# A change to a kernel

A Trainium2 kernel in raw Bass. Each change is traced through the code before it is run; then its result is given, and at the end why.

## The inputs

From the reference program:

~~~python
D_MODEL = 1024
BATCH = 1
SEQ = 256
DEPTH = 2
DEC_BATCH = 8
DEC_SEQ = 4
PAST_LEN = 2048
PAGE_SIZE = 128
MIX_WIDTH = D_MODEL
CONV_WIDTH = MIX_WIDTH // 2
CONV_K = 3
DN_HEADS = 4
DN_HEAD_DIM = (MIX_WIDTH - CONV_WIDTH) // DN_HEADS
DN_WIDTH = DN_HEADS * DN_HEAD_DIM
DN_CONV_K = 4
DN_CHUNK = 64
D_FF = 2816
N_EXPERTS = 8
TOP_K = 2
D_EXPERT = D_FF // 2
N_DENSE = (DEPTH + 1) // 2
N_MOE = DEPTH // 2
DEEPNORM_ALPHA = (2.0 * DEPTH) ** 0.25
DEEPNORM_BETA = (8.0 * DEPTH) ** -0.25
LN_EPS = 1e-5
RMS_EPS = 1e-6
OFF_CB = 0
OFF_CC = OFF_CB + CONV_WIDTH
OFF_CH = OFF_CC + CONV_WIDTH
OFF_QKV = OFF_CH + CONV_WIDTH
OFF_Z = OFF_QKV + 3 * DN_WIDTH
OFF_BETA = OFF_Z + DN_WIDTH
OFF_A = OFF_BETA + DN_HEADS
P_TOTAL = OFF_A + DN_HEADS
kernel_name = 'hymba_conv_gdn_deepnorm_adaln_step'
F32 = jnp.float32
_drawn_inputs = setup_inputs
def setup_inputs(seed: int = 0) -> dict:
    key = jax.random.key(seed)
    ks = jax.random.split(key, 32)
    nrm = jax.random.normal
    d = D_MODEL
    dt = jnp.exp(jax.random.uniform(ks[10], (DEPTH, DN_HEADS), F32, np.log(1e-3), np.log(1e-1)))
    return {
        'x_prompt': nrm(ks[0], (BATCH, SEQ, d), F32),
        'x_sample': nrm(ks[1], (DEC_BATCH, DEC_SEQ, d), F32),
        'state_conv': nrm(ks[2], (DEPTH, DEC_BATCH, CONV_K - 1, CONV_WIDTH), F32),
        'state_dn_conv': nrm(ks[3], (DEPTH, DEC_BATCH, DN_CONV_K - 1, 3 * DN_WIDTH), F32),
        'state_dn': 0.1 * nrm(ks[4], (DEPTH, DEC_BATCH, DN_HEADS, DN_HEAD_DIM, DN_HEAD_DIM), F32),
        'c_prompt': nrm(ks[5], (BATCH, d), F32),
        'c_sample': nrm(ks[6], (DEC_BATCH, d), F32),
        'w_in': nrm(ks[7], (DEPTH, d, P_TOTAL), F32) * d ** -0.5,
        'conv_w': nrm(ks[8], (DEPTH, CONV_K, CONV_WIDTH), F32) * CONV_K ** -0.5,
        'dn_conv_w': nrm(ks[9], (DEPTH, DN_CONV_K, 3 * DN_WIDTH), F32) * DN_CONV_K ** -0.5,
        'a_log': jnp.log(jax.random.uniform(ks[11], (DEPTH, DN_HEADS), F32, 1.0, 16.0)),
        'dt_bias': dt + jnp.log(-jnp.expm1(-dt)),
        'dn_norm_w': 1.0 + 0.02 * nrm(ks[12], (DEPTH, DN_HEAD_DIM), F32),
        'w_out': nrm(ks[13], (DEPTH, MIX_WIDTH, d), F32) * MIX_WIDTH ** -0.5 * DEEPNORM_BETA,
        'w_ada': nrm(ks[14], (DEPTH, d, 6 * d), F32) * d ** -0.5 * 0.2,
        'b_ada': 0.02 * nrm(ks[15], (DEPTH, 6 * d), F32),
        'ln_g': 1.0 + 0.02 * nrm(ks[16], (DEPTH, 2, d), F32),
        'ln_b': 0.02 * nrm(ks[17], (DEPTH, 2, d), F32),
        'w_ff_gate': nrm(ks[18], (N_DENSE, d, D_FF), F32) * d ** -0.5,
        'w_ff_up': nrm(ks[19], (N_DENSE, d, D_FF), F32) * d ** -0.5,
        'w_ff_down': nrm(ks[20], (N_DENSE, D_FF, d), F32) * D_FF ** -0.5 * DEEPNORM_BETA,
        'w_router': nrm(ks[21], (N_MOE, d, N_EXPERTS), F32) * d ** -0.5,
        'b_router': 0.01 * nrm(ks[22], (N_MOE, N_EXPERTS), F32),
        'w_exp_gate': nrm(ks[23], (N_MOE, N_EXPERTS, d, D_EXPERT), F32) * d ** -0.5,
        'w_exp_up': nrm(ks[24], (N_MOE, N_EXPERTS, d, D_EXPERT), F32) * d ** -0.5,
        'w_exp_down': nrm(ks[25], (N_MOE, N_EXPERTS, D_EXPERT, d), F32) * D_EXPERT ** -0.5 * DEEPNORM_BETA,
    }
def setup_inputs(seed=0):
    import zlib
    import numpy as np
    out = dict(_drawn_inputs(seed))
    spreads = {}
    factors = {'dn_norm_w': 7.359, 'b_router': 4.078}
    for name, (base, spread) in spreads.items():
        noise = np.random.default_rng([zlib.crc32(name.encode()), seed]).standard_normal(out[name].shape)
        drawn = base * np.exp(spread * noise) if base else spread * noise
        out[name] = jnp.asarray(drawn.astype(out[name].dtype))
    for name, factor in factors.items():
        out[name] = (out[name] * factor).astype(out[name].dtype)
    return out
~~~

## The kernel

This version passes the check below. Parts that the changes do not touch are left out, as marked.

~~~python
from contextlib import ExitStack
import concourse.bass as bass
from concourse import mybir
F32 = mybir.dt.float32
F32R = mybir.dt.float32r
ALU = mybir.AluOpType
ACT = mybir.ActivationFunctionType
AX_X = mybir.AxisListType.X
P = 128
D = 1024
KT = D // P
NP_ = 256
# ... lines 13 to 29 left out
NE = 8
DX = FF // 2
XT = DX // P
# ... lines 33 to 40 left out
RAW = 6
SPLIT = 2
W_IN = [('k', 8), ('k', 9), ('q', 6), ('q', 7), ('v', 10), ('v', 11),
# ... lines 44 to 49 left out
UNIT = 32
MOVING = 2 * N // UNIT - 1
NSLOT = (NE + MOVING) * UNIT
TT = 96
NTT = N // TT
SETS = 7
PER = P // UNIT
assert NE + MOVING == PER * (SETS - 1) + 1
WIDTH = [512, 512, 384]
RING = 3
XS = [(kind, c, k) for c in range(len(WIDTH)) for kind in ('gate', 'up') for k in range(KT)]
XS += [('down', h, k) for h in range(2) for k in range(XT)]
NX = len(XS)
LASTK = {'gate': KT - 1, 'up': KT - 1, 'down': XT - 1}
DOWN0 = XS.index(('down', 0, 0))
DOWN1 = XS.index(('down', 1, 0))
# ... lines 66 to 68 left out
def width(s):
    return WIDTH[XS[s][1]] if XS[s][0] != 'down' else 512
def set_of(j):
    return NE // PER + j // PER
def order(s):
    return [0, 1, 6, 2, 3, 4, 5] if s == NX - 1 else list(range(SETS))
def set_done(s, t):
    return SETS * s + order(s).index(t) + 1
# ... lines 77 to 90 stand in the diff
EARLY = 3
ACT_UG = [0, 1, 2, 3, 4, 6, 8, 10, 12, 14]
DVE_UG = [5, 7, 9, 11, 13, 15]
WIDE = (512, 512, P)
ROUTER_PE = ("logits_made", "logits_turned", "placed")
# ... lines 96 to 279 left out
STEPS = steps_of()
# ... lines 281 to 341 left out
        elif s[0] in ('pt', 'wo') and s[3] == 0:
# ... lines 343 to 351 left out
POS = positions()
# ... lines 353 to 392 left out
LOADS = []
# ... lines 394 to 405 left out
def slot_freed(slot):
    kind, v = LOADS[max(x for x in range(len(LOADS)) if x % RAW == slot)]
# ... lines 408 to 422 left out
def program(nc, ins, outs, steps=None):
    steps = STEPS if steps is None else steps
    with ExitStack() as ctx:
# ... lines 426 to 428 left out
        def S(name):
            if name not in sems:
                sems[name] = ctx.enter_context(nc.semaphore(name))
            return sems[name]
        bank = [ctx.enter_context(nc.psum_tensor(f"bank{i}", [P, 512], F32)) for i in range(8)]
        full = [S(f"bank_full{i}") for i in range(8)]
        read = [S(f"bank_read{i}") for i in range(8)]
# ... lines 436 to 450 left out
        ident = sb("ident", [P, P])
# ... lines 452 to 476 left out
        base = nc.sbuf_base
        base = (base + 63) // 64 * 64
# ... lines 479 to 578 left out
        def at_m(name, off, shape, dt=F32):
            n = 1
            for x in shape[1:]:
                n *= x
            assert mask_at + 4 * (off + n) <= limit, (name, mask_at + 4 * (off + n) - limit)
            return nc.alloc_sbuf_tensor_at(name, shape, dt, offset=mask_at + 4 * off)
# ... lines 585 to 590 left out
        SGX = nc.alloc_sbuf_tensor_at("SGX", [P, SETS - 1, 512], F32, offset=uh_at)
        SGU = nc.alloc_sbuf_tensor_at("SGU", [P, P], F32, offset=uh_at + 4 * (SETS - 1) * 512)
        ZO = nc.alloc_sbuf_tensor_at("ZO", [P, 3, D], F32, offset=uh_at)
        GT = nc.alloc_sbuf_tensor_at("GT", [P, 2, 512], F32, offset=uh_at + 4 * (3 * D + P))
        GTQ = nc.alloc_sbuf_tensor_at("GTQ", [P, 2, P], F32, offset=uh_at + 4 * (4 * D + P))
# ... lines 596 to 602 stand in the diff
        YH = at_m("YH", o, [P, SETS, 512], F32R)
        YL = at_m("YL", o + SETS * 512, [P, SETS, 512], F32R); o += 2 * SETS * 512
        assert KT * NSLOT <= 2 * SETS * 512
        ST = at_m("ST", o, [P, SETS, N], F32R); o += SETS * N
        GLB = at_m("GLB", o, [P, 2, D]); o += 2 * D
# ... lines 608 to 614 left out
        MASK4 = at_m("MASK4", o, [P, PER]); o += 8
# ... lines 616 to 620 left out
        IOTA = at_m("IOTA", o, [TT, NSLOT]); o += NSLOT
# ... lines 622 to 629 left out
        SAME = at_m("SAME", o, [P, UNIT])
# ... lines 631 to 634 left out
        FOURTH = at_m("FOURTH", o, [P, PER, UNIT])
# ... lines 636 to 646 left out
        GSEQ = at_m("GSEQ", o, [P, KT, NS]); o += KT * NS
        XID = at_m("XID", o, [TT, MOVING], mybir.dt.int32); o += MOVING + 7
        block = ctx.enter_context(nc.Block())
        def weights(s, j):
# ... lines 651 to 656 stand in the diff
            if v in ACT_UG:
                engine.wait_ge(S("ug_read_act"), ACT_UG.index(v) + 1)
            else:
                engine.wait_ge(S("ug_read_dve"), DVE_UG.index(v) + 1)
        def walk(fn):
            fills = [0] * 8
            for i, s in enumerate(steps):
# ... lines 664 to 673 left out
        def _(sp):
            owner = []
            def freed_by(kind):
                k, v = kind
# ... lines 678 to 680 left out
            def load(dst_cols, src, kind):
# ... lines 682 to 686 left out
                owner.append(kind)
            def step(s, i, base):
# ... lines 689 to 691 left out
                if k == 'start':
# ... lines 693 to 710 left out
                    with nc.allow_non_contiguous_dma("eight columns of w_in"):
# ... lines 712 to 763 left out
                elif k == 'moe':
                    w_of = {'gate': ins['w_exp_gate'], 'up': ins['w_exp_up'], 'down': ins['w_exp_down']}
                    for s_, (kind, c, k_) in enumerate(XS):
# ... lines 767 to 782 left out
                        if s_ in (RING + 1, RING + 2):
                            src = ins[('ln_g', 'ln_b')[s_ - RING - 1]][l, 1:2, :].rearrange("o (h q j) -> q o h j", h=2, q=PER)
                            for q in range(PER):
                                sp.dma_start(GLQ[UNIT * q:UNIT * q + UNIT, s_ - RING - 1, :].rearrange("p (h j) -> p h j", h=2),
                                             src[q].broadcast_to([UNIT, 2, P])).then_inc(S("p_loaded"), 16)
                    sp.wait_ge(S("y_done"), 3)
                    dst = outs[1].rearrange("s t (h q j) -> q (s t) h j", h=2, q=PER)
                    for q in range(PER):
                        sp.dma_start(dst[q], ZO[UNIT * q:UNIT * q + UNIT, 2, 0:2 * P].rearrange("p (h j) -> p h j", h=2)).then_inc(
                            S("y2_stored"), 16)
                    sp.wait_ge(S("y2_stored"), 16 * PER)
            walk(step)
        @block.gpsimd
        def _(pool):
# ... lines 797 to 870 left out
            for s_ in range(NX):
                for j in POOL_COPIES:
# ... lines 873 to 876 left out
                    pool.tensor_copy(weights(s_, NE + j).unsqueeze(1),
                                     XW[:, s_ % RING, bass.ds(unit[j], 1), 0:width(s_)]).then_inc(S("pool_copied"), 1)
        @block.tensor
        def _(pe):
# ... lines 881 to 921 left out
            def ada_half(l, c, n, half):
# ... lines 923 to 931 left out
                elif half == 1:
                    for d in (0, 2):
                        for x in range(2):
                            for y in range(2):
                                at, w_ = 32 * (2 * x + y), raw[:, (n + x) % RAW, (d + y) * 512:(d + y) * 512 + 512]
# ... lines 937 to 940 left out
            def step(s, i, base):
# ... lines 942 to 994 left out
                elif k == 'ba':
                    fill(base, 0)
                    slot = W_SLOT['pt', l, 0]
                    w_ = raw[:, slot, :].rearrange("p (k n) -> p k n", k=KT)
# ... lines 999 to 1033 left out
                elif k in ('pt', 'pa'):
# ... lines 1035 to 1041 left out
                    w_ = raw[:, slot, :].rearrange("p (k n) -> p k n", k=KT)
# ... lines 1043 to 1046 left out
                elif k == 'wo':
# ... lines 1048 to 1055 left out
                    elif t == 0:
                        wh = hi[half_of(x)][:, :].rearrange("p (k n) -> p k n", k=KT)
                        wl = lo[half_of(x)][:, :].rearrange("p (k n) -> p k n", k=KT)
                        for ds in [W_LOW[0:6]] + [(d,) for d in W_LOW[6:]]:
                            for y in range(2):
                                if y == 1 and ds[0] == W_LOW[0]:
                                    fill(base, 1)
                                for d in ds:
                                    if y == 0:
                                        pe.wait_ge(S("w_split"), KT * l + W_LOW.index(d) + 1)
# ... lines 1066 to 1083 left out
                elif k == 'gc':
# ... lines 1085 to 1091 left out
                    for b, u0, n_ in ((3, 0, 4), (6, 4, 4), (7, 8, 1)):
                        fill(base, b)
                        pe.matmul(bank[b][:, 0:n_ * P], ones[:, :], GU[:, u0:u0 + n_, :], start=True, stop=True).then_inc(full[b], 1)
# ... lines 1095 to 1143 left out
                elif k == 'X':
# ... lines 1145 to 1155 left out
                    else:
# ... lines 1157 to 1159 left out
                        for x, u in enumerate(us):
                            for to, up, down in corners(s[2]):
                                mm = pe.matmul(bank[GRP[s[3]][to]][down, x * s[2]:x * s[2] + s[2]], MT[up, u, down], Tm[up, u, up],
                                               start=True, stop=True)
                                if x == len(us) - 1:
                                    mm.then_inc(full[GRP[s[3]][to]], 1)
                elif k == 'Y' and s[2] >= 32:
                    us = GRP[s[3]][2]
                    for to in ((0, 1) if s[2] == 32 else (0,)):
                        pe.wait_ge(read[GRP[s[3]][to]], base[GRP[s[3]][to]])
# ... lines 1170 to 1202 left out
                elif k == 'c0':
# ... lines 1204 to 1216 left out
                    for x, m_ in enumerate((WM, QM)):
                        for q in range(NSEQ):
                            for h in range(H):
                                w_ = m_[:, h, :, :].rearrange("p q r -> p (q r)")[:, 32 * q:32 * q + 32]
# ... lines 1221 to 1232 left out
                elif k == 'c2':
# ... lines 1234 to 1246 left out
                    pe.matmul(bank[3][:, 0:P], WQ[:, 1, :], ident[:, :], start=False, stop=True).then_inc(full[3], 1)
# ... lines 1248 to 1338 left out
                elif k == 'moe':
# ... lines 1340 to 1375 left out
                    pe.wait_ge(S("router_dve"), ROUTER_DVE.index("sel_made") + 1)
# ... lines 1377 to 1386 left out
                    for h, b in ((0, 7), (1, 6)):
                        if b == 6:
                            pe.wait_ge(S("place_read"), 1)
                        for j in range(4):
                            who = mod[:, l, 5 * KT + 4 * h + j, 0:1].broadcast_to([P, P])
                            mm = pe.matmul(bank[b][:, j * P:j * P + P], who, ident[:, :], start=True, stop=True)
# ... lines 1393 to 1395 left out
                    for h in range(2):
                        for j in range(4):
                            mm = pe.matmul(bank[7][NS * j:NS * j + NS, h * P:h * P + P], GSEQ[:, 4 * h + j, :], ident[:, :],
# ... lines 1399 to 1434 left out
                    def set_waits(s_, t):
                        kind, c, k_ = XS[s_]
                        if t < NE // PER:
# ... lines 1438 to 1442 left out
                        if s_ == 0:
                            ug_read(pe, KT + UG_BANK.index(t))
                        if k_ == 0 and kind == 'up':
                            pe.wait_ge(S("gate_read"), SETS * c + t + 1)
                        elif s_ > 0 and k_ == 0 and kind == 'gate':
                            pe.wait_ge(S("up_read"), SETS * (c - 1) + t + 1)
                        elif k_ == 0 and c == 0 and kind == 'down':
                            pe.wait_ge(S("up_read"), SETS * 2 + t + 1)
                            pe.wait_ge(S("h_turned"), SETS * 2)
                        elif k_ == 0 and kind == 'down':
                            pe.wait_ge(S("yl_made"), t + 1)
                        if s_ == DOWN0 + KT and t == 0:
                            pe.wait_ge(S("h_turned"), SETS * 3)
# ... lines 1456 to 1470 stand in the diff
                            pe.wait_ge(S("share_made"), 1)
                        else:
                            pe.wait_ge(S("share_read"), t)
# ... lines 1474 to 1488 stand in the diff
                            if c < 2:
                                mm = pe.transpose(bank[7][:, j * P:j * P + P], xT[:, 4 * h + j, c * P:c * P + P], ident[:, :])
                            else:
                                mm = pe.matmul(bank[7][NS * j:NS * j + NS, 0:P], xT[:, 4 * h + j, NP_:N], ident[:, :], start=True, stop=True)
                        return mm
                    def scatter(b, c, t, ts):
                        for y, of in enumerate((YH, YL)):
                            for q in range(1 if c < 2 else PER):
                                to, st, w_ = (bank[b][:, :], ST[:, t, c * P:c * P + P], of[:, t, :]) if c < 2 else \
                                    (bank[b][NS * q:NS * q + NS, 0:P], ST[:, t, NP_:N].bitcast(F32),
                                     of[:, t, q * P:q * P + P].bitcast(F32))
                                mm = pe.matmul(to, st, w_, start=(t == ts[0] and y == 0), stop=(t == ts[-1] and y == 1))
# ... lines 1501 to 1506 left out
                    for s_ in range(NX):
                        for t in order(s_):
                            unit_set(s_, t)
                            if (s_, t) in AT7:
                                what, *of = AT7[s_, t]
# ... lines 1512 to 1523 stand in the diff
                                    mm = out(*of)
                                mm.then_inc(full[7], 1)
                    pe.wait_ge(read[7], base[7] + len(IN7))
                    for c in range(3):
                        for x, t in enumerate(order(NX - 1)):
# ... lines 1529 to 1537 left out
        def _(act):
# ... lines 1539 to 1556 left out
            def squares(d, n_):
                act.activation(XSQ[:, d:d + n_, :], xT[:, d:d + n_, :], ACT.Square).then_inc(S("x_squared"), 1)
# ... lines 1559 to 1566 left out
            def step(s, i, base):
# ... lines 1568 to 1570 left out
                if k == 'start':
                    act.wait_ge(S("c_loaded"), 32)
                    act.activation(CSI[:, :], CIN[:, :], ACT.Silu).then_inc(S("c_silu"), 1)
                    for d in range(1, KT, 2):
                        got(base, d)
                        act.copy(xT[:, d, :], bank[d][:, 0:N]).then_inc(read[d], 1)
# ... lines 1577 to 1580 left out
                elif k == 'ada':
                    if ada_ends(l, s[2]):
# ... lines 1583 to 1585 left out
                        act.copy(adas[:, :], bank[4][:, :]).then_inc(read[4], 1)
                elif k == 'nu':
# ... lines 1588 to 1590 left out
                    if which == 2:
                        act.wait_ge(full[7], base[7] + 1)
                        act.copy(IOTA[:, 0:P], bank[7][0:TT, P:2 * P]).then_inc(read[7], 1)
# ... lines 1594 to 1619 left out
                elif k == 'ba':
                    got(base, 7)
                    act.copy(pb[:, 0:N - NS], bank[7][:, 0:NP_])
                    act.copy(pb[:, NP_:NP_ + P].rearrange("p (h t) -> p h t", h=H), rep(bank[7][:, NP_:N], 1, H)).then_inc(read[7], 1)
# ... lines 1624 to 1640 left out
                elif k == 'ts':
                    j = THREE.index(s[1:])
                    n_ = next(p[0] for x, p in zip(STEPS, POS) if x == ('pt', *s[1:3], 0))
                    act.wait_ge(S(f"raw_full{n_ % RAW}"), 16 * (n_ // RAW + 1))
# ... lines 1645 to 1669 left out
                elif k == 'pt':
                    t = s[3]
                    b = t
                    if k == 'pt':
                        what, blk_ = W_IN[s[2]]
# ... lines 1675 to 1687 left out
                        elif what == 'c':
                            got(base, b)
                            act.wait_ge(read[t], base[t])
                            act.copy(CTM[:, t, :], bank[b][:, 0:N]).then_inc(read[b], 1)
# ... lines 1692 to 1725 left out
                elif k == 'st_out':
                    q = s[2]
                    got(base, 5)
                    act.copy(NST2[:, :] if q == 2 else NST[:, q * 512:q * 512 + 512], bank[5][0:27, :]).then_inc(read[5], 1)
# ... lines 1730 to 1747 left out
                elif k == 'mt':
                    for q, b in enumerate((2, 3, 6)):
                        got(base, b)
                        us = slice(4 * q, 4 * q + 4) if q < 2 else slice(8, 9)
                        w_ = (us.stop - us.start) * P
                        act.copy(MT[:, us, :], bank[b][:, 0:w_]).then_inc(read[b], 1)
                elif k == 'wt':
# ... lines 1755 to 1758 left out
                    act.copy(WM[:, :, :, 0:NT], bank[3][:, 0:P].rearrange("p (h q t) -> p h q t", h=H, q=NSEQ)).then_inc(read[3], 1)
                elif k == 'c0':
                    got(base, 7)
                    act.copy(OT[:, :, 0:P], bank[7][:, :].rearrange("p (h t) -> p h t", h=H)).then_inc(read[7], 1)
                elif k == 'c2':
                    got(base, 7)
                    act.copy(OT[:, :, P:NP_], bank[7][:, :].rearrange("p (h t) -> p h t", h=H)).then_inc(read[7], 1)
# ... lines 1766 to 1776 left out
                elif k == 'cs_out':
                    got(base, 6)
                    act.copy(NSC[:, :], bank[6][0:18, :]).then_inc(read[6], 1)
# ... lines 1780 to 1836 left out
                elif k == 'moe':
                    act.wait_ge(S("router_pe"), ROUTER_PE.index("logits_made") + 1)
                    act.copy(pb[:, 0:N], bank[6][:, 0:N]).then_inc(S("logits_copied"), 1)
                    def ut_hi(x):
                        act.wait_ge(S("ut_full"), x + 1)
                        v = slice(x // NTT * 512, x // NTT * 512 + 512)
                        act.copy(UTH[:, x % NTT, v], bank[x][0:TT, :]).then_inc(S("uth_made"), 1)
                    for x in range(3):
                        ut_hi(x)
                    act.wait_ge(S("router_dve"), ROUTER_DVE.index("logits_shifted") + 1)
# ... lines 1847 to 1849 left out
                    for x, (to, src) in enumerate(((GT[:, 0, :], bank[7][:, :]), (GT[:, 1, :], bank[6][:, :]),
                                                   (GTQ[:, :, :], bank[7][:, 0:2 * P].rearrange("p (h j) -> p h j", h=2)))):
                        act.wait_ge(S("rows_full"), x + 1)
                        act.copy(to, src).then_inc(S("rows_read"), 1)
                    act.wait_ge(S("nst_stored"), 64 * DEPTH)
                    unit = {}
                    def copy(s_, j):
                        act.copy(weights(s_, NE + j).unsqueeze(1),
                                 XW[:, s_ % RING, bass.ds(unit[j], 1), 0:width(s_)]).then_inc(S("act_copied"), 1)
                    shares = {6: 2, 8: 2, 10: 1, 12: 1, 14: 1}
                    js = list(ACT_COPIES)
                    for v in ACT_UG:
                        act.wait_ge(S("ug_full"), v + 1)
                        c0, c1 = UG_CUT[v // KT], UG_CUT[v // KT + 1]
                        act.copy(UG[:, v % KT, c0:c1], bank[UG_BANK[v % KT]][:, 0:c1 - c0]).then_inc(S("ug_read_act"), 1)
# ... lines 1865 to 1868 left out
                        for _ in range(shares.get(v, 0)):
                            j = js.pop(0)
                            unit[j] = act.value_load(XID[0:1, j:j + 1], min_val=0, max_val=NE - 1)
                            copy(0, j)
                    def read7(what):
                        act.wait_ge(full[7], base[7] + IN7.index(what) + 1)
                    for s_ in range(NX):
                        kind, c, k_ = XS[s_]
                        w_ = width(s_)
# ... lines 1878 to 1885 stand in the diff
                                    act.wait_ge(S("x_set"), set_done(s_, t))
                                    act.wait_ge(S("gsl_made"), 1)
                                    act.activation(YH[:, t, :], bank[t][:, :], ACT.Copy, scale=GSL[:, t:t + 1]).then_inc(S("yh_made"), 1)
                                else:
                                    act.wait_ge(S("spread"), c + 1)
                                    act.activation(YH[:, t, :], ZT[:, :], ACT.Copy).then_inc(S("yh_made"), 1)
                            js = [j for j in ACT_COPIES if set_of(j) == t]
                            if js and s_ + 1 < NX:
# ... lines 1894 to 1896 left out
                                for j in js:
                                    copy(s_ + 1, j)
# ... lines 1899 to 1905 left out
                            if (s_, t) not in AT7:
                                continue
                            what, *of = AT7[s_, t]
                            if what == 'mask':
# ... lines 1910 to 1924 stand in the diff
                                act.copy(ZO[:, x, WIDE[x] * h:WIDE[x] * h + WIDE[x]], bank[7][:, 0:WIDE[x]]).then_inc(read[7], 1)
                    exps()
                    for c in range(3):
                        act.wait_ge(S("y_made"), c + 1)
                        act.activation(RS[:, c:c + 1], MV[:, c, 1:2], ACT.Ln, bias=eps[:, 0:1],
                                       scale=1.0 if c < 2 else -1.0).then_inc(S("ln_rstd"), 1)
# ... lines 1931 to 1939 left out
        def _(dve):
# ... lines 1941 to 1948 left out
            def halves(row, width):
                s0 = NP_ + width
                return row[:, width:s0], row[:, s0:].rearrange("p (s t) -> p s t", s=NSEQ)[:, :, width:]
# ... lines 1952 to 1988 left out
            def w_low(l, d, x):
                dve.wait_ge(S("w_hi"), KT * l + W_HI.index(d) + 1)
# ... lines 1991 to 2002 left out
            def step(s, i, base):
# ... lines 2004 to 2006 left out
                w = lambda j, n_=NU: small[:, j:j + n_]
# ... lines 2008 to 2011 left out
                elif k == 'params':
# ... lines 2013 to 2023 left out
                    dve.nop().then_inc(S("par_made"), 1)
# ... lines 2025 to 2055 left out
                elif k == 'ba2':
# ... lines 2057 to 2067 left out
                    dve.nop().then_inc(S("ab_made"), 1)
# ... lines 2069 to 2077 left out
                elif k in ('pt', 'wo'):
                    t = s[3]
                    b = t
                    if k == 'wo':
# ... lines 2082 to 2093 left out
                        if s[2] == 3 and t == 1:
                            dve.wait_ge(read[b], base[b] + 1)
                            dve.nop().then_inc(S("x_added"), 1)
                    else:
                        what, blk_ = W_IN[s[2]]
                        if what == 'h':
# ... lines 2100 to 2108 left out
                            if j == CT - 1:
# ... lines 2110 to 2113 left out
                                dve.nop().then_inc(S("cs_taken"), 1)
# ... lines 2115 to 2150 left out
                elif k == 'norm':
# ... lines 2152 to 2163 left out
                    else:
                        dve.nop().then_inc(S("q_normed"), 1)
                elif k == 'gs':
# ... lines 2167 to 2170 left out
                    dve.nop().then_inc(read[2], 1)
                    dve.nop().then_inc(S("gc_made"), 1)
# ... lines 2173 to 2183 left out
                    for b in (3, 6, 7):
                        dve.nop().then_inc(read[b], 1)
# ... lines 2186 to 2225 left out
                elif k == 'att':
                    for q, b in enumerate((6, 7, 2)):
                        got(base, b)
                        us = slice(4 * q, 4 * q + 4) if q < 2 else slice(8, 9)
                        w_ = (us.stop - us.start) * P
                        dve.tensor_tensor(ATT[:, us, :], bank[b][:, 0:w_].rearrange("p (u t) -> p u t", t=P), GI[:, us, :],
                                          ALU.mult).then_inc(read[b], 1)
                elif k == 'kk':
# ... lines 2234 to 2244 left out
                    dve.nop().then_inc(S("m_made"), 1)
                elif k == 'tm':
# ... lines 2247 to 2250 left out
                    dve.tensor_tensor(TTm[:, :, :], rep(ident[:, :], 1, NU), TTm[:, :, :], ALU.subtract).then_inc(S("t_made"), 1)
# ... lines 2252 to 2274 left out
                elif k == 'X':
                    b, _, us = GRP[s[3]]
                    n_ = len(us)
                    if s[2] >= 32:
                        for to, up, down in corners(s[2]):
                            b = GRP[s[3]][to]
                            got(base, b)
                            dve.tensor_copy(X[down, us[0]:us[0] + n_, up],
                                            bank[b][down, 0:n_ * s[2]].rearrange("p (u t) -> p u t", u=n_)).then_inc(read[b], 1)
                        for to, _, _ in corners(s[2]):
                            dve.wait_ge(read[GRP[s[3]][to]], base[GRP[s[3]][to]] + 1)
                        return
                elif k == 'Y':
                    b, bt, us = GRP[s[3]]
                    n_ = len(us)
# ... lines 2290 to 2321 left out
                elif k == 'c2':
                    got(base, 3)
                    dve.tensor_copy(OT[:, :, NP_:N], bank[3][:, 0:P].rearrange("p (h t) -> p h t", h=H)).then_inc(S("o_dec"), 1)
                    dve.nop().then_inc(read[3], 1)
# ... lines 2326 to 2332 left out
                    dve.nop().then_inc(S("s2_made"), 1)
# ... lines 2334 to 2336 left out
                elif k == 'sa':
# ... lines 2338 to 2344 left out
                    if q == 1:
                        dve.wait_ge(read[7], base[7])
                        dve.nop().then_inc(S("sd_made"), 1)
# ... lines 2348 to 2358 left out
                elif k == 'lnm':
# ... lines 2360 to 2375 left out
                    dve.nop().then_inc(read[6], 1)
# ... lines 2377 to 2384 left out
                    dve.nop().then_inc(read[7], 1)
# ... lines 2386 to 2418 left out
                elif k == 'ffn':
                    dve.wait_ge(S("sd_stored"), 16)
                    dve.wait_ge(S("sp_stored"), 16)
                    def finish(r, c):
# ... lines 2423 to 2432 left out
                        dve.nop().then_inc(S("hf_made"), 1)
# ... lines 2434 to 2437 left out
                    for c in range(2):
                        dve.nop().then_inc(S(f"down_read{c}"), 1)
# ... lines 2440 to 2466 left out
                    dve.nop().then_inc(S("x_added"), 1)
                elif k == 'moe':
# ... lines 2469 to 2490 left out
                    dve.wait_ge(S("router_pe"), ROUTER_PE.index("logits_turned") + 1)
# ... lines 2492 to 2505 left out
                    dve.nop().then_inc(S("router_dve"), 1)
# ... lines 2507 to 2515 left out
                    dve.wait_ge(S("router_pe"), ROUTER_PE.index("placed") + 1)
                    place = bank[6][0:TT, 4 * NE:7 * NE].rearrange("p (c j) -> p c j", c=NTT)
                    then(dve.tensor_tensor(TMP8[:, :, :], rep(bank[6][0:TT, 7 * NE:8 * NE], 2, NE),
                                           rep(IOTA[:, UNIT - 1:NE * UNIT:UNIT], 1, NE), ALU.is_gt))
# ... lines 2520 to 2524 left out
                    then(dve.scalar_tensor_tensor(OVER[:, :, :], place, UNIT + 0.5, rep(SHIFT[:, :], 1, NTT), ALU.is_gt, ALU.mult))
                    dve.nop().then_inc(S("place_read"), 1)
                    then(dve.tensor_tensor(SLOT[:, :, :], SLOT[:, :, :], OVER[:, :, :], ALU.add))
                    def picked(to, src):
                        then(dve.tensor_tensor(PICK[:, :, :, :], rep(src, 1, 2), SE[:, :, :, :], ALU.mult))
                        then(dve.tensor_reduce(to.rearrange("p (x c) -> p x c", x=2), PICK[:, :, :, :], AX_X, ALU.add))
# ... lines 2531 to 2539 left out
                    first = slice(UG_CUT[0], UG_CUT[1])
                    begun = count[0]
                    def ones_of(c):
                        count[0] += 1
                        dve.tensor_scalar(OH[:, c, first], IOTA[:, first], S12[:, c:c + 1], None, ALU.is_equal).then_inc(S("dve_step"), 1)
                    ones_of(0)
                    ones_of(1)
                    for c in range(NTT):
                        dve.wait_ge(S("dve_step"), begun + c + 1)
                        dve.scalar_tensor_tensor(OH[:, c, first], IOTA[:, first], S12[:, NTT + c:NTT + c + 1],
                                                 OH[:, c, first].bitcast(F32), ALU.is_equal, ALU.add).then_inc(S("onehot_made"), 1)
# ... lines 2551 to 2557 left out
                    then(dve.tensor_scalar(IOTA[:, 4 * P:NSLOT], IOTA[:, 0:NSLOT - 4 * P], float(4 * P), None, ALU.add))
                    onehot(slice(UG_CUT[1], UG_CUT[2]))
                    dve.wait_ge(S("onehot_made"), NTT + 1)
                    dve.tensor_copy(OH[:, :, NSLOT:].rearrange("p c (q w) -> p c q w", w=UNIT),
                                    rep(OH[:, :, NSLOT - UNIT:NSLOT].bitcast(F32), 2, PER - 1))
                    then(dve.scalar_tensor_tensor(ENDS[:, :], UNITS[:, :], float(UNIT), AHEAD[:, :], ALU.mult, ALU.add))
                    then(dve.tensor_tensor(TMPX[:, :, :], rep(ENDS[:, :], 1, MOVING),
                                           rep(IOTA[:, UNIT - 1:MOVING * UNIT:UNIT], 2, NE), ALU.is_lt))
                    then(dve.tensor_reduce(XIDF[:, :], TMPX[:, :, :], AX_X, ALU.add))
                    dve.tensor_scalar(XID[:, :], XIDF[:, :], NE - 1.0, None, ALU.min).then_inc(S("units_known"), 1)
                    def gates():
# ... lines 2569 to 2577 left out
                        dve.tensor_copy(IDM[:, :, 0:TT], rep(ident[0:TT, 0:TT], 1, NTT))
# ... lines 2579 to 2583 left out
                    def copy(s_, j):
                        dve.tensor_copy(weights(s_, NE + j).unsqueeze(1),
                                        XW[:, s_ % RING, bass.ds(unit[j], 1), 0:width(s_)]).then_inc(S("dve_copied"), 1)
# ... lines 2587 to 2590 left out
                    for v in DVE_UG:
                        dve.wait_ge(S("ug_full"), v + 1)
                        c0, c1 = UG_CUT[v // KT], UG_CUT[v // KT + 1]
                        dve.tensor_copy(UG[:, v % KT, c0:c1], bank[UG_BANK[v % KT]][:, 0:c1 - c0]).then_inc(S("ug_read_dve"), 1)
                        if v == 7:
                            gates()
                        for _ in range(2 if v in (11, 15) else 1):
                            j = js.pop(0)
                            unit[j] = dve.value_load(XID[0:1, j:j + 1], min_val=0, max_val=NE - 1)
                            copy(0, j)
                    def mixed(b, c, h, signal, n_):
                        w_ = WIDE[c]
                        v = slice(w_ * h, w_ * h + w_)
                        gt = GT[:, h, :] if c < 2 else GTQ[:, h, :]
                        dve.tensor_tensor(ZT[:, 0:w_], bank[b][:, 0:w_], gt, ALU.mult).then_inc(signal, 1)
                        dve.wait_ge(signal, n_)
                        then(dve.tensor_tensor(ZO[:, c, v], ZT[:, 0:w_], ZO[:, c, v], ALU.add))
                        return dve.bn_stats(BS[:, c, h, :], ZO[:, c, v])
                    for s_ in range(NX):
                        kind, c, k_ = XS[s_]
                        w_ = width(s_)
                        if s_ == RING + 1:
                            then(dve.tensor_reduce(SAME[:, :], ident[:, :].rearrange("p (q i) -> p i q", q=PER), AX_X, ALU.add))
                            then(dve.tensor_scalar(FOURTH[:, :, :], rep(SAME[:, :], 1, PER), 1.0 / PER, None, ALU.mult))
                        for t in order(s_):
                            if k_ == LASTK[kind] and kind == 'up':
# ... lines 2617 to 2623 stand in the diff
                                    dve.wait_ge(S("yh_made"), SETS * c + order(s_).index(t) + 1)
                                    dve.scalar_tensor_tensor(YL[:, t, :], bank[t][:, :], GSL[:, t:t + 1], YH[:, t, :].bitcast(F32),
                                                             ALU.mult, ALU.subtract).then_inc(S("yl_made"), 1)
                                else:
                                    dve.wait_ge(S("x_set"), set_done(s_, t))
                                    dve.scalar_tensor_tensor(ZT[:, :].rearrange("p (q j) -> p q j", q=PER), rep(bank[t][:, 0:P], 1, PER),
                                                             GSL[:, t:t + 1], rep(MASK4[:, :], 2, P),
                                                             ALU.mult, ALU.mult).then_inc(S("spread"), 1)
                                    dve.wait_ge(S("yh_made"), SETS * c + order(s_).index(t) + 1)
                                    dve.tensor_tensor(YL[:, t, :], ZT[:, :], YH[:, t, :].bitcast(F32),
                                                      ALU.subtract).then_inc(S("yl_made"), 1)
                            js = [j for j in DVE_COPIES if set_of(j) == t]
                            if js and s_ + 1 < NX:
                                dve.wait_ge(S("x_set"), set_done(s_, t))
                                x_loaded(dve, s_ + 1, 0)
# ... lines 2639 to 2644 stand in the diff
                            if what == 'mask':
                                dve.wait_ge(read[7], base[7] + IN7.index(AT7[s_, t]) + 1)
                                dve.tensor_copy(GQ[:, t, :].rearrange("p (c x) -> p c x", c=NTT),
                                                bank[7][:, 0:NTT * (TT + 6)].rearrange("p (c w) -> p c w", c=NTT)[:, :, TT:]).then_inc(
# ... lines 2649 to 2655 left out
                            elif what == 'out':
                                dve.wait_ge(full[7], base[7] + IN7.index(AT7[s_, t]) + 1)
                                then(mixed(7, of[0], 0, read[7], base[7] + IN7.index(AT7[s_, t]) + 1))
# ... lines 2659 to 2667 left out
                    dve.wait_ge(S("p_loaded"), 160 + 32 + 32 * PER)
# ... lines 2669 to 2697 left out
def kernel(**inputs):
# ... lines 2699 to 2704 left out
    for name in _INS:
        a = _np.ascontiguousarray(inputs[name])
        arrays[f"in_{name}_dram"] = a
        ins[name] = nc.dram_tensor(f"in_{name}_dram", a.shape, _mybir.dt.from_np(a.dtype), kind="ExternalInput").ap()
    for i, shape in enumerate(_OUTS):
        outs.append(nc.dram_tensor(f"out_{i}_dram", shape, _mybir.dt.float32, kind="ExternalOutput").ap())
# ... lines 2711 to 2713 left out
~~~

## The check

Each version is built for the chip and then run in the instruction-level simulator with its race detector on. The run must end, and the outputs must be finite and agree with the reference within bounds. A version can fail by a data race, a semaphore race, a deadlock, NaN or inf, wrong values, a read of memory that it has not written, or a refusal by the build. The simulator fills memory that was never written with NaN and refuses most reads of bytes that still belong to an earlier tile.

## Change 1, to the kernel above

~~~diff
--- before.py
+++ after.py
@@ -77,14 +77,14 @@
 def copied(js, s, t):
     return len(js) * s + sum(set_of(j) <= t for j in js)
 AT7 = {(2, t): ('mask', t) for t in range(SETS)}
-for _c in range(len(WIDTH)):
-    for _t, _at in enumerate(((1, 0), (1, 2), (1, 4), (1, 6), (2, 1), (2, 3), (2, 5))):
-        AT7[2 * KT * (_c + 1) + _at[0], _at[1]] = ('turn', _c, _t)
 for _x in range(6):
     AT7[DOWN0 + 3 + _x // 3, 2 * (_x % 3)] = ('rest', _x % 3, _x // 3)
 for _c in range(3):
     AT7[DOWN1 + 2 + _c, 0] = ('out', _c)
 IN7 = [('iota',)] + [AT7[_at] for _at in sorted(AT7)]
+TURN = {(2 * KT * (_c + 1) + 1 + _t, 3): (_c, _t) for _c in range(2) for _t in range(SETS - 1)}
+TURN |= {(2 * KT * (_c + 1) + SETS - 1, 5): (_c, SETS - 1) for _c in range(2)}
+TURN |= {(DOWN0 + 1 + _t // 2, 2 + 3 * (_t % 2)): (2, _t) for _t in range(SETS)}
 UG_CUT = (0, NSLOT // 2, NSLOT)
 NUG = 2 * KT
 UG_BANK = (0, 6, 7, 1, 2, 3, 4, 5)
@@ -596,7 +596,7 @@
         UTH = at_m("UTH", 0, [TT, NTT, D], F32R)
         UTL = at_m("UTL", NTT * D, [TT, NTT, D], F32R)
         OH = at_m("OH", 2 * NTT * D, [TT, NTT, NSLOT + P - UNIT], F32R)
-        HX = at_m("HX", 0, [P, XT, NSLOT])
+        HX = at_m("HX", 0, [P, XT * NSLOT])
         o = max(XT * NSLOT, 2 * NTT * D + NTT * (NSLOT + P - UNIT))
         CPU = at_m("CPU", o, [P, 512]); o += 512
         UG = at_m("UG", o, [P, KT, NSLOT])
@@ -651,6 +651,11 @@
             if j < NE:
                 return XW[:, s % RING, j, 0:width(s)]
             return CPU[:, 0:width(s)] if j == NE + MOVING - 1 else CP[:, j - NE, 0:width(s)]
+        def split_columns(s, u):
+            return weights(s, u).rearrange("p (j q i) -> p q j i", q=PER, i=UNIT)
+        def h_of(c, u, n=1):
+            first = c * (PER * (SETS - 1) + 1) * WIDTH[0] // PER + u * WIDTH[c] // PER
+            return HX[:, first:first + n * WIDTH[c] // PER]
         def x_loaded(engine, s, half):
             engine.wait_ge(S(f"x_full{(2 * s + half) % RAW}"), 16 * (s // RING + 1))
         def ug_read(engine, v):
@@ -1456,15 +1461,25 @@
                     def unit_set(s_, t):
                         kind, c, k_ = XS[s_]
                         set_waits(s_, t)
-                        x_ = HX if kind == 'down' else UG
-                        for q in range(PER if t < SETS - 1 else width(s_) // P):
-                            if t < SETS - 1:
-                                u = PER * t + q
-                                to, w_ = bank[t][UNIT * q:UNIT * q + UNIT, 0:width(s_)], weights(s_, u)
-                            else:
-                                u = PER * t
-                                to, w_ = bank[t][UNIT * q:UNIT * q + UNIT, 0:P], weights(s_, u)[:, q * P:q * P + P]
-                            mm = pe.matmul(to, x_[:, k_, UNIT * u:UNIT * u + UNIT], w_, start=(k_ == 0), stop=(k_ == LASTK[kind]))
+                        units = range(PER * t, PER * t + PER if t < SETS - 1 else PER * t + 1)
+                        if kind == 'down':
+                            for q in range(PER):
+                                if t < SETS - 1:
+                                    u = PER * t + q
+                                    to, w_ = bank[t][UNIT * q:UNIT * q + UNIT, :], weights(s_, u)
+                                else:
+                                    u = PER * t
+                                    to, w_ = bank[t][UNIT * q:UNIT * q + UNIT, 0:P], weights(s_, u)[:, q * P:q * P + P]
+                                h_ = h_of(k_ // 4, u)[:, k_ % 4 * UNIT:k_ % 4 * UNIT + UNIT]
+                                mm = pe.matmul(to, h_, w_, start=(k_ == 0), stop=(k_ == LASTK[kind]))
+                        else:
+                            n_ = width(s_) // PER
+                            for x, u in enumerate(units):
+                                w_ = split_columns(s_, u)
+                                for q in range(PER):
+                                    mm = pe.matmul(bank[t][UNIT * q:UNIT * q + UNIT, n_ * x:n_ * x + n_],
+                                                   UG[:, k_, UNIT * u:UNIT * u + UNIT], w_[:, q, :, :],
+                                                   start=(k_ == 0 and x == 0), stop=(k_ == LASTK[kind] and u == units[-1]))
                         mm.then_inc(S("x_set"), 1)
                     def mask(t):
                         if t == 0:
@@ -1474,15 +1489,6 @@
                         for c in range(NTT):
                             mm = pe.matmul(bank[7][:, c * (TT + 6):c * (TT + 6) + TT + 6], OH[:, c, t * P:t * P + P], IDM[:, c, :],
                                            start=True, stop=True)
-                        return mm
-                    def turn_h(c, t):
-                        pe.wait_ge(S("up_read"), SETS * c + t + 1)
-                        n_f = WIDTH[c] // P
-                        if t == SETS - 1:
-                            n_ = UNIT * n_f
-                            return pe.transpose(bank[7][:, 0:n_], SGU[0:n_, :], ident[0:n_, 0:n_])
-                        for f in range(n_f):
-                            mm = pe.transpose(bank[7][:, f * P:f * P + P], SGX[:, t, f * P:f * P + P], ident[:, :])
                         return mm
                     def turn_x(c, h):
                         for j in range(4):
@@ -1512,12 +1518,10 @@
                                 pe.wait_ge(read[7], base[7] + IN7.index(AT7[s_, t]))
                                 if AT7[s_, t] == ('mask', 0):
                                     ug_read(pe, KT + UG_BANK.index(7))
-                                if AT7[s_, t] == ('turn', 0, 0):
+                                if AT7[s_, t] == ('rest', 0, 0):
                                     pe.wait_ge(S("share_read"), SETS)
                                 if what == 'mask':
                                     mm = mask(*of)
-                                elif what == 'turn':
-                                    mm = turn_h(*of)
                                 elif what == 'rest':
                                     mm = turn_x(*of)
                                 else:
@@ -1878,8 +1882,10 @@
                         for t in order(s_):
                             if k_ == LASTK[kind] and kind == 'gate':
                                 act.wait_ge(S("x_set"), set_done(s_, t))
+                                if c > 0:
+                                    act.wait_ge(S("h_turned"), SETS * (c - 1) + t + 1)
                                 dst, src = (SGX[:, t, 0:w_], bank[t][:, 0:w_]) if t < SETS - 1 else \
-                                    (SGU[0:w_ // PER, :], bank[t][0:w_ // PER, 0:P])
+                                    (SGU[:, 0:w_ // PER], bank[t][:, 0:w_ // PER])
                                 act.activation(dst, src, ACT.Silu).then_inc(S("gate_read"), 1)
                             elif k_ == LASTK[kind] and kind == 'down':
                                 if t < SETS - 1:
@@ -1910,15 +1916,6 @@
                                 read7(AT7[s_, t])
                                 act.copy(ST[:, of[0], :].rearrange("p (c w) -> p c w", c=NTT),
                                          bank[7][:, 0:NTT * (TT + 6)].rearrange("p (c w) -> p c w", c=NTT)[:, :, 0:TT]).then_inc(read[7], 1)
-                            elif what == 'turn':
-                                read7(AT7[s_, t])
-                                x, y = of
-                                n_f = WIDTH[x] // P
-                                n_ = P if y < SETS - 1 else UNIT
-                                act.copy(HX[:, 4 * x:4 * x + n_f, y * P:y * P + n_],
-                                         bank[7][:, 0:n_f * n_].rearrange("p (f w) -> p f w", f=n_f)).then_inc(read[7], 1)
-                                act.wait_ge(read[7], base[7] + IN7.index(AT7[s_, t]) + 1)
-                                act.nop().then_inc(S("h_turned"), 1)
                             elif what == 'rest':
                                 read7(AT7[s_, t])
                                 x, h = of
@@ -2617,7 +2614,7 @@
                                 dve.wait_ge(S("x_set"), set_done(s_, t))
                                 dve.wait_ge(S("gate_read"), SETS * c + t + 1)
                                 v, src = (SGX[:, t, 0:w_], bank[t][:, 0:w_]) if t < SETS - 1 else \
-                                    (SGU[0:w_ // PER, :], bank[t][0:w_ // PER, 0:P])
+                                    (SGU[:, 0:w_ // PER], bank[t][:, 0:w_ // PER])
                                 dve.tensor_tensor(v, v, src, ALU.mult).then_inc(S("up_read"), 1)
                             elif k_ == LASTK[kind] and kind == 'down':
                                 if t < SETS - 1:
@@ -2639,6 +2636,13 @@
                                 x_loaded(dve, s_ + 1, 1)
                                 for j in js:
                                     copy(s_ + 1, j)
+                            if (s_, t) in TURN:
+                                x, y = TURN[s_, t]
+                                dve.wait_ge(S("up_read"), SETS * x + y + 1)
+                                if y < SETS - 1:
+                                    dve.transpose(h_of(x, PER * y, PER), SGX[:, y, 0:WIDTH[x]]).then_inc(S("h_turned"), 1)
+                                else:
+                                    dve.transpose(h_of(x, PER * y), SGU[:, 0:WIDTH[x] // PER]).then_inc(S("h_turned"), 1)
                             if (s_, t) not in AT7:
                                 continue
                             what, *of = AT7[s_, t]
~~~

### Trace

1. Hunks in order.
 - Constants: `('turn', …)` leaves `AT7` and so `IN7`, which orders bank 7. A new dict `TURN` gives (s, t) places.
 - `HX` becomes flat, `[P, XT * NSLOT]`.
 - New helpers `split_columns` and `h_of`.
 - PE `unit_set`: gate/up matmuls change operand layout and start/stop in banks 0..6; down reads `HX` through `h_of`.
 - PE `turn_h` is removed. The `share_read` wait moves from `('turn', 0, 0)` to `('rest', 0, 0)`.
 - ACT gate: a new wait on `h_turned`, and the `SGU` slice changes.
 - ACT `turn` branch is removed (copy to `HX`, `read[7]`, `h_turned`).
 - DVE up: the `SGU` slice changes.
 - DVE: new transposes `SGX`/`SGU` → `HX`, which increment `h_turned`.

2. Numbers. N = 288 follows from NP_ = 256 and 32 decode rows, so MOVING = 17, NSLOT = 800 and there are 25 units. XT = 11. XS has 48 gate/up steps and 22 down steps, so NX = 70, DOWN0 = 48 and DOWN1 = 59.

3. Does `h_of` stay inside `HX`? For c = 0, first = u*128. For c = 1 it is 3200 + u*128. For c = 2 it is 6400 + u*96, and the last unit ends at 6400 + 24*96 + 96 = 8800 = 11*800. It fits exactly, with no overlap between chunks.

4. Does the layout give the right product?
 - Gate/up writes partitions 32q..32q+31 (slots) and columns n_*x + 32j + i, from weight column 128j + 32q + i.
 - The Vector transpose works on independent 32×32 blocks, as the Trainium skill's VectorE page states. So partition 32q+i, column 128x + 32j + slot holds feature 128j + 32q + i.
 - Down step k_ takes `h_of(k_ // 4, u)[:, k_ % 4 * UNIT:…]`. For k_ = 0 that is chunk 0, j = 0; for k_ = 5, chunk 1, j = 1; for k_ = 10, chunk 2, j = 2 at columns 64..95 of 96.
 - The partition is the feature within the 128-block, as `down` rows need. Set 6 has one unit, `SGU[:, 0:128]` or 0:96, and follows the same mapping. Values agree.

5. Do the accumulation flags hold? In bank t, quadrant q, the first matmul is x = 0 with start at k_ = 0, which clears the bits over that bank and quadrant. For x = 1..3 the start flag is false, the columns are disjoint and the bits are clear, so they overwrite. From k_ = 1 on everything adds. This is the first idiom of the skill's PSUM page. The stop flag only on the last unit has no hardware effect, per the same page. The moving operand is `[P, j, 32]` against a 2-D output, the same free count (128 or 96); `GU[:, u0:u0 + n_, :]` is used against a 2-D output too.

6. Who writes `SGU[:, 0:w/4]`? ACT's Silu writes it, then DVE multiplies in place after `gate_read`. The bank rows now cover all four quadrants for both widths, since q runs over PER. Nothing unwritten is read.

7. Can ACT's gate for c overwrite `SGX[t]` before the transposes of c-1? Turns of c = 0 sit at (17,3), (18,3) … (22,3) and (22,5). The gate of c = 1 ends at s = 23, behind `h_turned` ≥ t+1. DVE reaches those turns needing only its own `up_read` and earlier sets, so no cycle forms. Chunk 1 turns at s = 33..38, before gate step 39. This closes on `act.wait_ge(S("h_turned"), SETS * (c - 1) + t + 1)`.

8. Does PE read `HX` only after it is written? At s = 48 it waits for 14, covering chunks 0 and 1. At s = 56 (k_ = 8), t = 0, it waits for 21. Chunk 2 turns at (49,2), (49,5), (50,2), (50,5), (51,2), (51,5), (52,2), all before 56. No deadlock, no early read. The older contents under `HX` (one-hots read by the masks at s = 2) are used long before s = 17.

9. The removed block also ordered something else. `SGX` is 6*512 floats at `uh_at`, and `ZO` `[P, 3, D]` lies at the same `uh_at`. So who orders the 'rest' writes of `ZO` after the chunk-2 reads of `SGX`? Formerly turns went through bank 7 ahead of the rests in `IN7`, so PE's `turn_x` and ACT's copy followed every turn. That chain has gone.

10. Places of the rests: `AT7[DOWN0 + 3 + _x // 3, 2 * (_x % 3)]`.
 - (51,0): x = 0, h = 0 → `ZO` floats 0..511 = `SGX[0]`.
 - (51,2): floats 1024..1535 = `SGX[2]`.
 - (51,4): x = 2, h = 0 → floats 2048..2175 = `SGX[4]`, columns 0..127.
 - (52,0), (52,2) and (52,4): `SGX[1]`, `SGX[3]` and `SGX[4]` columns 128..255.

11. The reader: TURN (2, 4) is at DVE (51,2), `dve.transpose(h_of(2, 16, 4), SGX[:, 4, 0:384])`. It includes columns 0..127, which ACT overwrites at (51,4). Being earlier in the loop does not order it, because DVE and ACT are different engines.
 - ACT's side: the branch is `read7(AT7[s_, t])`, `x, h = of`, then the copy into `ZO`. It waits only on `full[7]`.
 - PE's side: (51,4) runs `unit_set`, then waits on `read[7]` (ACT's increments) and, only at ('rest', 0, 0), on `share_read` ≥ 7, which belongs to the masks. `turn_x` waits on nothing.

12. Could PE's `unit_set(51, 4)` imply the DVE transpose at (51,2)? Copies used in step 51 are made by DVE in its iteration s = 50 (`copy(s_ + 1, j)`), so they prove progress through s = 50 at most. PE's printed `h_turned` waits are 14 at s = 48 and 21 at s = 56, on either side. DVE at (51,2) may itself still be waiting for the s = 52 weight load in `x_loaded`, while PE passes to (51,4). Some set_waits lines and a few ACT lines are left out; the unchanged passing version had no need there for a wait on this transpose. The suspicion stands.

13. The others: turn (2, 0) at (49,2) against ACT (51,0), and turn (2, 2) at (50,2) against (51,2), may be ordered indirectly through DVE copies that PE needs. `SGX[4]` against (51,4) has no such chain.

14. Bank 7 otherwise: the mask's DVE reads end at `share_read` 7, which PE awaits before the first rest. This closes.

15. Weighing: layout, flags, counts and space hold. The remaining fault is an unordered write by ACT into `ZO[:, 2, 0:128]` against the DVE transpose reading `SGX[:, 4, 0:384]`. A race detector should report it whatever the timing. Wrong values would follow only if ACT won the race. The forecast is a data race.

Verdict before the run: it fails with a data race (chance of passing: 12 in 100).

### Result

The version failed with a data race.

~~~text
RaceCondition: Single-core race (core 0)
WRITE(ZO_133) without proper synchronization with prior op READ(SGX_131) which is DVE instruction #1364, but this WRITE is only synchronized with DVE instructions through #1363.
Prior Instruction I-20224 : DVE StreamTranspose wait:S[up_read]>=17 out=[dt.float32@HX_139_set+7168:[[8800, 128], [1, 384]]] in=[dt.float32@SGX_131_set+1024:[[3072, 128], [1, 384]]]  update:S[h_turned]++1
Current Instruction I-16450 : ACT TensorCopy wait:S[bank_full7]>=62 out=[dt.float32@ZO_133_set+1024:[[3072, 128], [1, 512]]] in=[dt.float32@bank7_set:[[512, 128], [1, 512]]]  update:S[bank_read7]++1
~~~

## Trying a fix

Steps 9 to 13 found the fault. `h_turned` is incremented by turn (2, 2): its wait `up_read` >= 17 is 14 + 2 + 1. The pair is `SGX[2]` against rest (1, 0), both at float 1024, which step 13 thought possibly ordered; ACT waits only on `bank_full7` >= 62.

~~~diff
--- before.py
+++ after.py
@@ -1920,4 +1920,5 @@
                                 read7(AT7[s_, t])
                                 x, h = of
+                                act.wait_ge(S("h_turned"), SETS * 2 + min(2 * x + h, 4) + 1)
                                 act.copy(ZO[:, x, WIDE[x] * h:WIDE[x] * h + WIDE[x]], bank[7][:, 0:WIDE[x]]).then_inc(read[7], 1)
                     exps()
~~~

The waits become 15, 17, 19, 16, 18 and 19, one for each rest, and each covers the transpose of the `SGX` set that its `ZO` copy overwrites. The latest, at (51, 4), needs the DVE turn at (51, 2), which needs only earlier matmuls and loads, so no cycle should form. No space changes. The remaining risk is a second ordering that the removed bank 7 chain supplied through left-out lines, or a fault in values that this race hid. Chance of passing: 84 in 100.

The patched version passed the check.

The run confirms that waits on `h_turned` remove the race and form no cycle; the patched version was not run on a chip. The patch cures the fault and gives up no part of the change. From (51, 4) on, 19 already includes the 16, 18 and 19 that follow. The forecast's "needs only earlier matmuls and loads" is false: DVE's earlier `up_read` work also waits for ACT's `gate_read`.

## Why change 1 failed

The deciding rule is from the Trainium skill's architecture page: engines run in parallel, and unsynchronised access to the same memory is a real hazard. A chip is exposed too; whether ACT wins the race there is not run.

Before the change, PE itself read `SGX` in `turn_h`, and the rests followed in `IN7` through `read[7]`, so each copy into `ZO` came after those reads.

The trace in hindsight. Steps 9 to 11 decided it: the `ZO`/`SGX` overlay, the lost bank-7 chain, and an ACT copy that waits only on `full[7]`.

The trace built its case on `SGX[4]`. Step 13 left the pair that the message names as "may be ordered indirectly", and the result settles that it is not ordered. The `SGX[0]` and `SGX[4]` pairs are not named; the patched version covers them as well, with no run that tests them alone.

Step 7 is false in "needing only its own `up_read` and earlier sets": DVE also passes `x_loaded(dve, s_ + 1, 1)` before its copies. The passing run shows no cycle. In step 4, "column 128x" holds for chunks 0 and 1 only; in chunk 2 each unit has 96 columns, so it is 96x.

Step 12 rested partly on left-out `set_waits` lines and on a guess about the old version's needs.

To carry over. When a read moves from one engine to another, list the later writers of any bytes that overlap its source, under whatever name, and find the wait that covers the new reader itself rather than the instruction just before it on its queue.
